# A change to a kernel

A Trainium2 kernel in Tile. Each change is traced through the code before it is run; then its result is given, and at the end why.

## The inputs

From the reference program:

~~~python
D_MODEL = 1024
BATCH = 1
SEQ = 1024
DEPTH = 2
CTX_LEN = 256
GRID_W = 64
EPS = 1e-6
NEG_INF = -1e30
GLA_HEADS = 6
GLA_DK = 32
GLA_DV = 64
GLA_LOWRANK = 16
GLA_TAU = 16.0
GLA_CHUNK = 16
ROPE_BASE = 10000.0
SC_WIDTH = 256
SC_GROUPS = 4
NA_HEADS = 6
NA_DH = 64
NA_WIN_ROWS = 8
NA_WIN_COLS = 16
FFN_DIM = 2816
GLA_QK = GLA_HEADS * GLA_DK
GLA_V = GLA_HEADS * GLA_DV
NA_W = NA_HEADS * NA_DH
MIX_WIDTH = GLA_V + SC_WIDTH + NA_W
IN_SPLIT = (GLA_QK, GLA_QK, GLA_V, GLA_LOWRANK, GLA_LOWRANK, GLA_V,
            SC_WIDTH, SC_WIDTH, SC_WIDTH, NA_W, NA_W, NA_W)
IN_WIDTH = 2 * GLA_QK + 2 * GLA_V + 2 * GLA_LOWRANK + 3 * SC_WIDTH + 3 * NA_W
kernel_name = "hybrid_gla_shortconv_natten_dit"
_drawn_inputs = setup_inputs
def setup_inputs(seed: int = 0) -> dict:
    key = jax.random.key(seed)
    ks = jax.random.split(key, 24)
    nrm = lambda k, shape, s: jax.random.normal(k, shape, jnp.float32) * s
    return {
        "x": nrm(ks[0], (BATCH, SEQ, D_MODEL), 1.0),
        "c": nrm(ks[1], (BATCH, D_MODEL), 1.0),
        "ctx": nrm(ks[2], (BATCH, CTX_LEN, D_MODEL), 1.0),
        "c_ctx": nrm(ks[3], (D_MODEL,), 1.0),
        "w_ada": nrm(ks[4], (DEPTH, D_MODEL, 6 * D_MODEL), 0.5 * D_MODEL ** -0.5),
        "b_ada": nrm(ks[5], (DEPTH, 6 * D_MODEL), 0.02),
        "norm_mix_g": 1.0 + nrm(ks[6], (DEPTH, D_MODEL), 0.05),
        "norm_ffn_g": 1.0 + nrm(ks[7], (DEPTH, D_MODEL), 0.05),
        "w_in": nrm(ks[8], (DEPTH, D_MODEL, IN_WIDTH), D_MODEL ** -0.5),
        "gla_wg2_fw": nrm(ks[9], (DEPTH, GLA_LOWRANK, GLA_QK), GLA_LOWRANK ** -0.5),
        "gla_bg_fw": nrm(ks[10], (DEPTH, GLA_QK), 0.02),
        "gla_wg2_bw": nrm(ks[11], (DEPTH, GLA_LOWRANK, GLA_QK), GLA_LOWRANK ** -0.5),
        "gla_bg_bw": nrm(ks[12], (DEPTH, GLA_QK), 0.02),
        "gla_norm_g": 1.0 + nrm(ks[13], (DEPTH, GLA_DV), 0.05),
        "sc_conv_w": nrm(ks[14], (DEPTH, 3, SC_WIDTH), 3 ** -0.5),
        "sc_conv_b": nrm(ks[15], (DEPTH, SC_WIDTH), 0.02),
        "na_rpb": nrm(ks[16], (DEPTH, NA_HEADS, 2 * NA_WIN_ROWS - 1, 2 * NA_WIN_COLS - 1), 0.02),
        "w_out": nrm(ks[17], (DEPTH, MIX_WIDTH, D_MODEL), MIX_WIDTH ** -0.5),
        "ffn_w_up": nrm(ks[18], (DEPTH, D_MODEL, 2 * FFN_DIM), D_MODEL ** -0.5),
        "ffn_conv_w": nrm(ks[19], (DEPTH, 3, 2 * FFN_DIM), 3 ** -0.5),
        "ffn_conv_b": nrm(ks[20], (DEPTH, 2 * FFN_DIM), 0.02),
        "ffn_w_down": nrm(ks[21], (DEPTH, FFN_DIM, D_MODEL), FFN_DIM ** -0.5),
        "final_norm_g": 1.0 + nrm(ks[22], (D_MODEL,), 0.05),
    }
def setup_inputs(seed=0):
    import zlib
    import numpy as np
    out = dict(_drawn_inputs(seed))
    spreads = {}
    factors = {'gla_wg2_fw': 2.91,
     'gla_bg_fw': 8.0,
     'gla_wg2_bw': 2.886,
     'gla_bg_bw': 8.0,
     'gla_norm_g': 6.475,
     'sc_conv_b': 8.0,
     'na_rpb': 64.0,
     'ffn_conv_b': 6.868,
     'norm_ffn_g': 2.9}
    for name, (base, spread) in spreads.items():
        noise = np.random.default_rng([zlib.crc32(name.encode()), seed]).standard_normal(out[name].shape)
        drawn = base * np.exp(spread * noise) if base else spread * noise
        out[name] = __import__('jax').numpy.asarray(drawn.astype(out[name].dtype))
    for name, factor in factors.items():
        out[name] = (out[name] * factor).astype(out[name].dtype)
    return out
~~~

## The kernel

This version passes the check below. Parts that the changes do not touch are left out, as marked.

~~~python
from contextlib import ExitStack
import numpy as np
import concourse.bass as bass
import concourse.tile as tile
from concourse import mybir
F32 = mybir.dt.float32
F32R = mybir.dt.float32r
U32 = mybir.dt.uint32
AF = mybir.ActivationFunctionType
ALU = mybir.AluOpType
P = 128
D = 1024
# ... lines 13 to 15 left out
T = NCTX + NLAT
NT = T // P
# ... lines 18 to 28 left out
L0, L1 = slice(NCTX, NCTX + HN), slice(NCTX + HN, T)
# ... lines 30 to 37 left out
PB_GNG = PB_BG + 3
PB_GFIN = PB_GNG + 1
NP_COLS = PB_GFIN + 8
# ... lines 41 to 50 left out
SB = 256
# ... lines 52 to 54 left out
def kernel_body(ctx, tc, A, n_layers=2):
    nc = tc.nc
    V, S, G, PE, SY = nc.vector, nc.scalar, nc.gpsimd, nc.tensor, nc.sync
    PSUM = bass.MemoryType.PSUM
    DRAM = bass.MemoryType.DRAM
# ... lines 60 to 64 left out
    pD = ctx.enter_context(tc.tile_pool(name="pD", bufs=1, space=DRAM))
    PS = {}
    def open_pool(name, side, bufs=1):
        return tc.alloc_tile_pool(name=name, bufs=bufs, side=side, reuse_waits="tile")
    def open_psum(**kinds):
        for key, bufs in kinds.items():
# ... lines 71 to 75 left out
    def bank(n=512):
        return PS["s"].tile([P, 512], F32, tag="s", name="sb_")[:, :n]
    def dbank():
        return PS["d"].tile([P, 512], F32, tag="d", name="db_")
    def const(name, shape, dt=F32):
        t = pc.tile(shape, dt, tag="c_" + name, name="c_" + name)
        SY.dma_start(out=t, in_=A[name])
# ... lines 83 to 88 left out
    prm = [const(f"prm{l}", [P, NP_COLS]) for l in range(n_layers)]
    nbg = [pc.tile([P, 3], F32, tag=f"nbg{l}", name=f"nbg{l}") for l in range(n_layers)]
    for l in range(n_layers):
        V.tensor_scalar(out=nbg[l], in0=prm[l][:, PB_BG:PB_BG + 3], scalar1=-1.0, scalar2=None, op0=ALU.mult)
    eps_t = pc.tile([P, 1], F32, tag="eps", name="eps")
    V.memset(eps_t, EPS)
    mod = [pc.tile([P, 48, 2], F32, tag=f"mod{l}", name=f"mod{l}") for l in range(n_layers)]
    am = [[pc.tile([P, 8, 2], F32, tag=f"am{l}_{i}", name=f"am{l}_{i}") for i in range(2)]
          for l in range(n_layers)]
    gf = pc.tile([P, 8], F32, tag="gf", name="gf")
    V.tensor_scalar(out=gf, in0=prm[n_layers - 1][:, PB_GFIN:PB_GFIN + 8], scalar1=-0.5, scalar2=None,
                    op0=ALU.mult)
# ... lines 101 to 108 left out
    def wunit(src, n=1024, pool=None):
        st = pW.tile([P, n], F32, tag="wst", name="wst", bufs=2)
        SY.dma_start(out=st, in_=src)
# ... lines 112 to 115 left out
        with tc.high_priority():
            S.activation(out=hi, in_=st, func=AF.Copy)
            V.tensor_tensor(out=lo, in0=st, in1=hi.bitcast(F32), op=ALU.subtract)
        return hi, lo
    def mm3(ps, whi, wlo, hhi, hlo, first, last):
        PE.matmul(ps, whi, hhi, start=first, stop=False)
        PE.matmul(ps, whi, hlo, start=False, stop=False)
        PE.matmul(ps, wlo, hhi, start=False, stop=last)
    cT = pc.tile([P, 46], F32, tag="cT", name="cT")
    SY.dma_start(out=cT, in_=A["cT"])
# ... lines 126 to 128 left out
    def ada_steps(l, j0, nj, bufs=2):
        gw = nj * 32
        acc, st = [], {}
        def load(k):
            st[k] = ada_pool[0].tile([P, 4 * gw], F32, tag="ada_w", name="ada_w", bufs=bufs)
            SY.dma_start(out=st[k], in_=A["w_ada"][l, k * P:(k + 1) * P, j0 * P:(j0 + nj) * P])
        def step(k):
# ... lines 136 to 141 left out
            ps = dbank() if "d" in PS else bank()
            for g in range(4):
                PE.matmul(ps[32 * g:32 * g + 32, :gw], cT[:, 2 * k:2 * k + 32], st[k][:, g * gw:(g + 1) * gw],
# ... lines 145 to 149 left out
            if k == KD - 1:
                pt = dbank() if "d" in PS else bank()
                for s in range(nj // 4):
                    PE.transpose(pt[:, s * P:(s + 1) * P], acc[0][:, s * P:(s + 1) * P], ident)
# ... lines 154 to 161 left out
    def ada_chain(l, j0s, nj):
        gw = nj * 32
        todo, st, acc = [(j0, k) for j0 in j0s for k in range(KD)], {}, {}
        def load(i):
            j0, k = todo[i]
            st[i] = ada_pool[0].tile([P, 4 * gw], F32, tag="ada_w", name="ada_w")
            SY.dma_start(out=st[i], in_=A["w_ada"][l, k * P:(k + 1) * P, j0 * P:(j0 + nj) * P])
        def step(i):
            j0, k = todo[i]
            ps = bank()
            for g in range(4):
                PE.matmul(ps[32 * g:32 * g + 32, :gw], cT[:, 2 * k:2 * k + 32], st[i][:, g * gw:(g + 1) * gw],
# ... lines 174 to 181 left out
            if k == KD - 1:
                pt = bank()
                for s in range(nj // 4):
                    PE.transpose(pt[:, s * P:(s + 1) * P], acc[j0][:, s * P:(s + 1) * P], ident)
# ... lines 186 to 197 left out
    def ada_scale(l, i, k0=0, k1=KD):
        jt = 8 if i == 0 else 32
        gp = PB_GMIX if i == 0 else PB_GFFN
        a = am[l][i][:, k0:k1]
        V.tensor_scalar(out=a, in0=mod[l][:, jt + k0:jt + k1, :], scalar1=1.0, scalar2=-0.5,
                        op0=ALU.add, op1=ALU.mult)
        V.tensor_tensor(out=a, in0=a, in1=prm[l][:, gp + k0:gp + k1][:, :, None].to_broadcast([P, k1 - k0, 2]),
                        op=ALU.mult)
    def rstd(pool, tb, after_ffn, nsq=2, nw=2):
        t0, n = tb
# ... lines 208 to 211 left out
        else:
            ms = dbank() if "d" in PS else bank()
        for e in range(2):
# ... lines 215 to 223 left out
            PE.matmul(ms[:, :n], ones, acc[:, :n], start=(e == 0), stop=(e == 1))
        y = pool.tile([P, 512], F32, tag="n_acc0", name="n_y")
        w = pool.tile([P, 512], F32, tag="n_acc1" if nw == 2 else "n_w", name="n_w", bufs=nw)
        S.activation(out=y[:, :n], in_=ms[:, :n], func=AF.Ln, bias=eps_t[:, 0:1])
        S.activation(out=y[:, :n], in_=y[:, :n], func=AF.Exp, scale=-0.5)
        S.activation(out=w[:, :n], in_=y[:, :n], func=AF.Square)
        V.scalar_tensor_tensor(out=w[:, :n], in0=ms[:, :n], scalar=EPS, in1=w[:, :n],
                               op0=ALU.add, op1=ALU.mult)
        V.scalar_tensor_tensor(out=w[:, :n], in0=w[:, :n], scalar=-3.0, in1=y[:, :n],
                               op0=ALU.add, op1=ALU.mult)
# ... lines 234 to 237 left out
            return
        pinned[0] = last_silu[0]
        with tc.issue_after(last_silu[0].ins):
            S.preload_act_table_set("natural_log_exp_and_others")
    def scaled(out, k, t0, n, g, w):
        V.scalar_tensor_tensor(out=out, in0=X[k][:, t0:t0 + n], scalar=g, in1=w[:, :n],
                               op0=ALU.mult, op1=ALU.mult)
    def modulated(pool, l, i, tb, w):
        t0, n = tb
        v = 1 if t0 == 0 else 0
        for k in range(KD):
            hh, hl = H[k]
            if pool is None:
                t = X[k][:, t0:t0 + n]
            elif k % 2 == 0:
                t2 = pool[k // 2 % 2].tile([P, T], F32, tag="f_v", name="n_t")
                t = t2[:, 0:512]
            else:
                t = t2[:, 512:NLAT]
            scaled(t[:, :n], k, t0, n, am[l][i][:, k, v:v + 1], w)
            sh = mod[l][:, (0 if i == 0 else 24) + k, v:v + 1]
            S.activation(out=hh[:, t0:t0 + n], in_=t[:, :n], func=AF.Identity, bias=sh)
            V.scalar_tensor_tensor(out=hl[:, t0:t0 + n], in0=t[:, :n], scalar=sh,
                                   in1=hh[:, t0:t0 + n].bitcast(F32), op0=ALU.add, op1=ALU.subtract)
    def in_proj_steps(l, ct, tbs, evac):
        whi, wlo = wunit(A["win"][l, ct])
        for tb in tbs:
            run_background(1)
            t0, n = tb
            ps = dbank()
            for k in range(KD):
                mm3(ps[:, :n], whi[:, k * P:(k + 1) * P], wlo[:, k * P:(k + 1) * P],
                    H[k][0][:, t0:t0 + n], H[k][1][:, t0:t0 + n], k == 0, k == KD - 1)
                if k < KD - 1:
                    yield n
            with tc.high_priority():
                evac(ps, t0, n)
            yield n
    def norm_in(pool, stats, l, tiles):
        pin_exp_ln()
        for k in range(KD):
            halloc(k)
        ws = [wunit(A["win"][l, ct]) for ct, _ in tiles]
        first = [None]
        def products(i, t0, n):
            (whi, wlo), evac = ws[i], tiles[i][1]
            ps = dbank()
            for k in range(KD):
                mm3(ps[:, :n], whi[:, k * P:(k + 1) * P], wlo[:, k * P:(k + 1) * P],
                    H[k][0][:, t0:t0 + n], H[k][1][:, t0:t0 + n], k == 0, k == KD - 1)
            with tc.high_priority():
                evac(ps, t0, n)
        for b, tb in enumerate(TB_NEXT):
            if b == 0:
                with tc.high_priority():
                    w = rstd(stats, tb, True)
            modulated(pool, l, 0, tb, w)
            for i in range(len(tiles)):
                if tb[0] > 0:
                    products(i, *tb)
                if i == 0 and b + 1 < len(TB_NEXT):
                    w = rstd(stats, TB_NEXT[b + 1], True)
    def in_proj(l, ct, tbs, evac):
        for _ in in_proj_steps(l, ct, tbs, evac):
            pass
    dense = []
    fn = [0]
    def fill(cols):
        while dense and (cols is None or cols > 0):
            try:
                n = next(dense[0])
                cols = None if cols is None else cols - n
            except StopIteration:
# ... lines 311 to 318 stand in the diff
        for name, src, shape, dt in (("wg", f"wg{l}", [P, 3, P], F32),
                                     ("smask", "smask", [P, TG[0][1]], F32), ("zmask", "zmask", [P, 4, 32], F32)):
            cst[name] = pA.tile(shape, dt, tag="gc_" + name, name="gc_" + name)
            SY.dma_start(out=cst[name], in_=A[src])
        vtok = pA.tile([P, NT, 384], F32, tag="vtok", name="vtok")
        cosT = pA.tile([P, NLAT], F32, tag="g_D0", name="g_cos")
        sinT = pA.tile([P, NLAT], F32, tag="g_St", name="g_sin")
        SY.dma_start(out=cosT, in_=A["cos"])
        SY.dma_start(out=sinT, in_=A["sin"])
        for i, ct in enumerate(T_QK):
            def ev_qk(ps, t0, n, i=i):
                raw = pB.tile([P, 512], F32, tag="p_raw", name="p_raw", bufs=2)
                S.activation(out=raw[:, :n], in_=ps[:, :n], func=AF.Copy, scale=qs1[:, i:i + 1])
                if t0 >= NCTX:
                    c0 = t0 - NCTX
                    sh = pB.tile([P, 512], F32R, tag="p_lo", name="p_lo", bufs=2).bitcast(F32)
                    V.stream_shuffle(sh[:, :n], raw[:, :n], [j ^ 1 for j in range(32)])
                    V.tensor_tensor(out=raw[:, :n], in0=raw[:, :n], in1=cosT[:, c0:c0 + n], op=ALU.mult)
# ... lines 337 to 342 stand in the diff
        ps = dbank()
        for k in range(KD):
            for i in range(2):
                for g, (t0, n) in enumerate(TG):
                    PE.matmul(ps[32 * g:32 * g + 32, :n], w[:, 32 * k:32 * k + 32],
                              H[k][i][:, t0:t0 + n].bitcast(F32),
                              start=(k == 0 and i == 0), stop=(k == KD - 1 and i == 1))
        for g, (t0, n) in enumerate(TG):
            S.activation(out=glr[32 * g:32 * g + 32, :n], in_=ps[32 * g:32 * g + 32, :n], func=AF.Copy)
        for i, ct in enumerate(T_V):
            def ev_v(ps, t0, n, i=i):
                raw = pB.tile([P, 512], F32, tag="p_raw", name="p_raw", bufs=2)
                S.activation(out=raw[:, :n], in_=ps[:, :n], func=AF.Copy)
                pt = bank()
                for s in range(n // P):
                    PE.transpose(pt[:, s * P:(s + 1) * P], raw[:, s * P:(s + 1) * P], ident)
# ... lines 359 to 373 stand in the diff
            S.activation(out=raw[:, :n], in_=ps[:, :n], func=AF.Copy)
            SY.dma_start(out=rd[l][p, :, t0:t0 + n], in_=raw[:, :n])
        return T_R[p], ev_r
    def log_sigmoid(pool, src, n, bias, tag):
        a = pool.tile([P, TG[0][1]], F32, tag=tag + "a", name=tag + "a")[:, :n]
        m = pool.tile([P, TG[0][1]], F32, tag=tag + "m", name=tag + "m")[:, :n]
        if bias is None:
            S.activation(out=a[:, :n], in_=src, func=AF.Abs)
            S.activation(out=m[:, :n], in_=src, func=AF.Relu, scale=-1.0)
        else:
            S.activation(out=a[:, :n], in_=src, func=AF.Abs, bias=bias[0])
            S.activation(out=m[:, :n], in_=src, func=AF.Relu, scale=-1.0, bias=bias[1])
# ... lines 386 to 397 stand in the diff
        bg = (prm[l][:, PB_BG + p:PB_BG + p + 1], nbg[l][:, p:p + 1])
        for g, (t0, n) in enumerate(TG):
            r = slice(32 * g, 32 * g + 32)
            fill(FZ)
            z = bank(n)
            PE.matmul(z, wgt[r, p, :], glr[r, :n], start=True, stop=True)
            m, a = log_sigmoid(pA, z, n, bg, "g_y")
            V.tensor_tensor(out=m[:, :n], in0=m[:, :n], in1=a[:, :n], op=ALU.add)
            V.tensor_tensor_scan(Pc[0:64, t0:t0 + n], smask[0:64, :n], m[0:64, :n], 0.0, ALU.mult, ALU.add)
            V.tensor_tensor_scan(Pc[64:128, t0:t0 + n][:, ::-1], smask[64:128, :n][:, ::-1],
                                 m[64:128, :n][:, ::-1], 0.0, ALU.mult, ALU.add)
        P3 = Pc.rearrange("p (t c) -> p t c", c=P)
        Rf = pA.tile([P, NT, 4], F32, tag="g_Rf", name="g_Rf")
        V.tensor_copy(out=Rf[0:64, :, 1:4], in_=P3[0:64, :, 31:127:32])
        V.tensor_copy(out=Rf[0:64, :, 0:1], in_=P3[0:64, :, 127:128])
        V.tensor_copy(out=Rf[64:128, :, 1:4], in_=P3[64:128, :, 32:128:32])
        V.tensor_copy(out=Rf[64:128, :, 0:1], in_=P3[64:128, :, 0:1])
        Ds = pA.tile([P, NT], F32, tag="g_Ds", name="g_Ds")
        V.memset(Ds[:, 0:1], 0.0)
        S.activation(out=Ds[0:64, 1:NT], in_=Rf[0:64, 0:NT - 1, 0], func=AF.Exp, scale=IT)
        S.activation(out=Ds[64:128, 1:3], in_=Rf[64:128, 0:2, 0][:, ::-1], func=AF.Exp, scale=IT)
        S.activation(out=Ds[64:128, 3:NT], in_=Rf[64:128, 3:NT, 0][:, ::-1], func=AF.Exp, scale=IT)
        D0 = pA.tile([P, P, NT], F32, tag="g_D0", name="g_D0")
        S.activation(out=D0, in_=Ds[:, None, :].to_broadcast([P, P, NT]), func=AF.Copy)
        qt, qr = QROWS[p]
        kt, kr = KROWS[p]
        def load2(tag, tile_i, row, t0, n):
            t = w256(tag, 2)
            for h in range(2):
                SY.dma_start(out=t[64 * h:64 * h + 64, :n], in_=qkd[l][tile_i, row:row + 64, t0:t0 + n])
            return t
        for t0 in range(0, T, SB):
            n, ti, nt = SB, t0 // P, SB // P
            kk = load2("g_k", kt, kr, t0, n)
            e = w256("g_e0", 2)
            G.tensor_tensor(out=e.rearrange("p (t c) -> p t c", c=P),
                            in0=Rf[:, ti:ti + nt, 0:1].to_broadcast([P, nt, P]),
                            in1=P3[:, ti:ti + nt, :], op=ALU.subtract)
            S.activation(out=e, in_=e, func=AF.Exp, scale=IT)
            V.tensor_tensor(out=e, in0=e, in1=kk, op=ALU.mult)
            fill(FS)
            pt = bank(n)
            for s in range(nt):
                PE.transpose(pt[:, s * P:(s + 1) * P], e[:, s * P:(s + 1) * P], ident)
            ket = w256("g_ket", 2)
            S.activation(out=ket, in_=pt, func=AF.Copy)
            fill(FS)
            u = bank(n)
            for s in range(nt):
                PE.matmul(u[:, s * P:(s + 1) * P], ket[:, s * P:(s + 1) * P],
                          vtok[:, ti + s, p * P:(p + 1) * P], start=True, stop=True)
            u3 = u.rearrange("p (t c) -> p c t", c=P)
            nf = min(nt, NT - 1 - ti)
            lo = 3 if ti == 2 else ti
            nb = ti + nt - lo
            s_hi = (2 if ti < 2 else 12) - lo
            for h in range(2):
                rf, rb = slice(32 * h, 32 * h + 32), slice(64 + 32 * h, 96 + 32 * h)
                c = slice(64 * h, 64 * h + 64)
                S.activation(out=St[rf, c, ti + 1:ti + 1 + nf], in_=u3[rf, c, 0:nf], func=AF.Copy)
                S.activation(out=St[rb, c, s_hi - nb + 1:s_hi + 1], in_=u3[rb, c, lo - ti:lo - ti + nb][:, :, ::-1],
                             func=AF.Copy)
        Sf = St.rearrange("p c s -> p (c s)")
        V.tensor_tensor_scan(Sf, D0.rearrange("p c s -> p (c s)"), Sf, 0.0, ALU.mult, ALU.add)
        for t0 in range(tbs[0][0], T, SB):
            n, ti, nt = SB, t0 // P, SB // P
            def r3(t, c=P):
# ... lines 465 to 470 stand in the diff
            for j in range(nt):
                sb = (1 if ti < 2 else 11) - ti - j
                G.tensor_copy(out=sw[64:128, j * P:(j + 1) * P], in_=St[64:128, :, sb])
            e0 = w256("g_e0", 2)
            P32 = Pb.rearrange("p (t c) -> p t c", c=32)
            G.tensor_tensor(out=r3(e0, 32), in0=P32, in1=P32[:, :, 15:16].to_broadcast([P, 4 * nt, 32]),
                            op=ALU.subtract)
            g0 = w256("g_g0")
            S.activation(out=g0, in_=e0, func=AF.Exp, scale=IT)
            S.activation(out=e0, in_=e0, func=AF.Exp, scale=-IT)
            k0 = w256("g_k0")
            V.tensor_tensor(out=k0, in0=e0, in1=kk, op=ALU.mult)
# ... lines 483 to 514 stand in the diff
            fill(FO)
            zp = bank(n)
            z4 = zp.rearrange("p (t g c) -> p t g c", g=4, c=32)
            xp = bank()
            x4 = xp.rearrange("p (t h c) -> p t h c", t=2, h=2)
            for s in range(nt):
                for c in range(4):
                    cs = slice(32 * c, 32 * c + 32)
                    PE.matmul(z4[cs, s], k0[:, s * P + 32 * c:s * P + 32 * c + 32], zq0[:, s, :, cs],
                              start=True, stop=True)
# ... lines 525 to 537 stand in the diff
                              zp.rearrange("p (t c) -> p t c", c=P))
            at = pA.tile([P, 2, 2, P], F32, tag="g_at", name="g_at", bufs=2)
            S.activation(out=at.rearrange("p t h c -> p (t h c)"), in_=xp, func=AF.Copy)
            for c in range(4):
                cs = slice(32 * c, 32 * c + 32)
                (V if c < 2 else G).tensor_tensor(out=at[cs, :, :, cs], in0=zdt[cs, :, 0:2], in1=zdt[cs, :, 2:4], op=ALU.add)
            fill(FO)
            op = bank(n)
            for s in range(nt):
                oc = slice(s * P, (s + 1) * P)
                PE.matmul(op[:, oc], sw[:, oc], qd[:, oc], start=(s == 0), stop=False, skip_group_check=True)
            for s in range(nt):
                oc = slice(s * P, (s + 1) * P)
                for h in range(2):
                    PE.matmul(op[64 * h:64 * h + 64, oc], vtok[:, ti + s, p * P + 64 * h:p * P + 64 * h + 64],
                              at[:, s, h, :], start=False, stop=True, skip_group_check=True)
            o_ = w256("g_o")
            S.activation(out=o_, in_=op, func=AF.Copy)
            sq = w256("g_sq")
            S.activation(out=sq, in_=op, func=AF.Square)
            fill(FO)
            ms = bank(n)
            PE.matmul(ms, bones, sq, start=True, stop=True)
            rt = w256("g_r", 2)
            SY.dma_start(out=rt, in_=rd[l][p, :, t0:t0 + n])
            m, a = log_sigmoid(pA, rt, n, None, "g_y")
            ex = w256("g_sq")
            S.activation(out=ex, in_=ms, func=AF.Ln, bias=eps_t[:, 0:1])
            V.scalar_tensor_tensor(out=ex, in0=ex, scalar=0.5, in1=a, op0=ALU.mult, op1=ALU.add)
            V.tensor_tensor(out=ex, in0=m, in1=ex, op=ALU.add)
            S.activation(out=ex, in_=ex, func=AF.Exp, scale=-1.0)
            V.scalar_tensor_tensor(out=o_, in0=o_, scalar=prm[l][:, PB_GNG:PB_GNG + 1], in1=rt,
                                   op0=ALU.mult, op1=ALU.mult)
            G.tensor_tensor(out=o_, in0=o_, in1=ex, op=ALU.mult)
            SY.dma_start(out=mixd[l][p, :, t0:t0 + n], in_=o_)
    def segs(tbs):
        return ((0, NCTX), (NCTX, NLAT)) if tbs[0][0] == 0 else ((NCTX, NLAT),)
    def conv_taps(v, src, w, tbs, off=0):
        for s0, n in segs(tbs):
            a = s0 + off
            V.scalar_tensor_tensor(out=v[:, s0 + 1:s0 + n], in0=src[:, a:a + n - 1], scalar=w[:, 0:1],
                                   in1=v[:, s0 + 1:s0 + n], op0=ALU.mult, op1=ALU.add)
            V.scalar_tensor_tensor(out=v[:, s0:s0 + n - 1], in0=src[:, a + 1:a + n], scalar=w[:, 2:3],
                                   in1=v[:, s0:s0 + n - 1], op0=ALU.mult, op1=ALU.add)
    def short_conv(l, j, pB, tbs, scv):
        cx = pB.tile([P, T], F32, tag="s_cx", name="s_cx")
        cv = pB.tile([P, T], F32, tag="s_cv", name="s_cv", bufs=2)
        scv.append(cv)
        w = prm[l][:, PB_SCW + 3 * j:PB_SCW + 3 * j + 3]
        bi = prm[l][:, PB_SCB + j:PB_SCB + j + 1]
        def ev_c(ps, t0, n):
            S.activation(out=cx[:, t0:t0 + n], in_=ps[:, :n], func=AF.Copy)
        def ev_x(ps, t0, n):
            V.tensor_tensor(out=cx[:, t0:t0 + n], in0=ps[:, :n], in1=cx[:, t0:t0 + n], op=ALU.mult)
            S.activation(out=cv[:, t0:t0 + n], in_=cx[:, t0:t0 + n], func=AF.Identity, scale=w[:, 1:2], bias=bi)
        def ev_b(ps, t0, n):
            V.tensor_tensor(out=cv[:, t0:t0 + n], in0=ps[:, :n], in1=cv[:, t0:t0 + n], op=ALU.mult)
        yield from in_proj_steps(l, T_SC + 3 * j, tbs, ev_c)
        yield from in_proj_steps(l, T_SC + 3 * j + 1, tbs, ev_x)
        conv_taps(cv, cx, w, tbs)
        yield from in_proj_steps(l, T_SC + 3 * j + 2, tbs, ev_b)
    nq = [pD.tile([3, 64, 2, 2, T], F32, tag=f"nq{l}", name=f"nq{l}") for l in range(n_layers)]
    nk = [pD.tile([2, 3, P, T], F32, tag=f"nk{l}", name=f"nk{l}") for l in range(n_layers)]
    nvd = [pD.tile([3, P, T], F32, tag=f"nvd{l}", name=f"nvd{l}") for l in range(n_layers)]
    def na_proj(l, p, pB):
        last = l == n_layers - 1
        def put(j, ps, t0, n):
            hi = pB.tile([P, 512], F32R, tag="p_hi", name="p_hi", bufs=2)
            lo = pB.tile([P, 512], F32R, tag="p_lo", name="p_lo", bufs=2)
            src, oh, ol = ps[:, :n], hi[:, :n], lo[:, :n]
            if j == 0 and t0 > 0:
                src = src.rearrange("p (r b c) -> p b r c", b=4, r=8)
                oh, ol = (o.rearrange("p (b r c) -> p b r c", b=4, r=8) for o in (oh, ol))
            if j == 0:
                S.activation(out=oh, in_=src, func=AF.Copy, scale=0.125)
                for b in range(4) if t0 > 0 else (slice(None),):
                    o, i, h = ((ol[:, b], src[:, b], oh[:, b]) if t0 > 0 else (ol, src, oh))
                    V.scalar_tensor_tensor(out=o, in0=i, scalar=0.125, in1=h.bitcast(F32),
                                           op0=ALU.mult, op1=ALU.subtract)
            else:
                S.activation(out=oh, in_=src, func=AF.Copy)
                V.tensor_tensor(out=ol, in0=src, in1=oh.bitcast(F32), op=ALU.subtract)
            for part, t in ((0, hi), (1, lo)):
                if j == 0:
                    for h in range(2):
                        SY.dma_start(out=nq[l][p, :, part, h, t0:t0 + n], in_=t[64 * h:64 * h + 64, :n].bitcast(F32))
                else:
                    SY.dma_start(out=nk[l][part, p, :, t0:t0 + n], in_=t[:, :n].bitcast(F32))
# ... lines 626 to 629 left out
        def ev_v(ps, t0, n):
            raw = pB.tile([P, 512], F32, tag="p_raw", name="p_raw", bufs=2)
            V.tensor_copy(out=raw[:, :n], in_=ps[:, :n])
            SY.dma_start(out=nvd[l][p, :, t0:t0 + n], in_=raw[:, :n])
# ... lines 634 to 636 left out
    def na_scores(out3, h, qb, ks, kview):
        PE.matmul(out3, qb[:, 0, h], kview(ks[h]), start=True, stop=False)
        PE.matmul(out3, qb[:, 1, h], kview(ks[h]), start=False, stop=True)
    def na_queries(l, p, pA, c0):
        qb = pA.tile([P, 2, 2, P], F32R, tag="a_q", name="a_q", bufs=4)
        for i in range(2):
            SY.dma_start(out=qb[64 * i:64 * i + 64].rearrange("r a h t -> r (a h) t").bitcast(F32),
                         in_=nq[l][p].rearrange("r a h t -> r (a h) t")[:, :, c0:c0 + P])
        return qb
    def na_softmax(pA, qb, ks, win):
# ... lines 647 to 650 left out
        sc = bank()
# ... lines 652 to 656 left out
        if win is not None:
# ... lines 658 to 660 left out
            for h in range(2):
                sl = bank(nl)
                na_scores(sl.rearrange("p (r c) -> p r c", c=w), h, qb, ks,
                          lambda t: t[:, NCTX:].rearrange("p (r c) -> p r c", c=GW)[:, r0:r0 + NROW, c0:c0 + w])
                V.tensor_tensor_reduce(out=bt[:, h], in0=sl, in1=bt[:, h], scale=1.0, scalar=-3e38,
                                       op0=ALU.add, op1=ALU.max, accum_out=m1[:, h:h + 1])
        context(1)
        if win is not None:
            V.scalar_tensor_tensor(out=nm, in0=m1, scalar=-1.0, in1=nm, op0=ALU.mult, op1=ALU.min)
        for h in range(2):
            S.activation(out=pcx[:, h * NCTX:(h + 1) * NCTX], in_=sc[:, h * NCTX:(h + 1) * NCTX], func=AF.Exp,
                         bias=nm[:, h:h + 1], accum_out=sm[:, h:h + 1])
        if win is not None:
            for h in range(2):
                S.activation(out=bt[:, h], in_=bt[:, h], func=AF.Exp, bias=nm[:, h:h + 1],
                             accum_out=sm[:, 2 + h:3 + h])
            V.tensor_tensor(out=sm[:, 0:2], in0=sm[:, 0:2], in1=sm[:, 2:4], op=ALU.add)
        V.reciprocal(out=sm[:, 0:2], in_=sm[:, 0:2])
        dg = pA.tile([P, 2, P], F32, tag="a_dg", name="a_dg", bufs=2)
        for h in range(2):
            G.tensor_scalar(out=dg[:, h], in0=ident, scalar1=sm[:, h:h + 1], scalar2=float(D), op0=ALU.mult, op1=ALU.mult)
        return pcx, dg
    def na_values(pA, pcx, dg, win, vt, vtc, o, rb):
        chunks = [[], []]
        if win is not None:
            bt, r0, c0, w = win
            w4 = 4 * w
            for h in range(2):
                b = bank()
                for i in range(3):
                    PE.transpose(b[:w4, i * P:(i + 1) * P], bt[:, h, i * w4:(i + 1) * w4], ident)
                pl = pA.tile([P, 3 * P], F32, tag=f"a_pl{h}", name=f"a_pl{h}")
                if h == 0:
                    S.activation(out=pl[:w4], in_=b[:w4, :3 * P], func=AF.Copy)
# ... lines 695 to 697 left out
        b = bank()
        for i in range(4):
            PE.transpose(b[:, i * P:(i + 1) * P], pcx[:, i * P:(i + 1) * P], ident)
        pc_ = pA.tile([P, 512], F32, tag="a_pc", name="a_pc")
        S.activation(out=pc_, in_=b, func=AF.Copy)
# ... lines 703 to 706 left out
        for h in range(2):
            PE.matmul(rb[64 * h:64 * h + 64, :], ones[:, 0:64], dg[:, h], start=True, stop=True)
        nch = len(chunks[0])
        for i in range(nch):
            for h in range(2):
                PE.matmul(o[64 * h:64 * h + 64, :], *chunks[h][i], start=(i == 0), stop=(i == nch - 1))
    def na_pair(l, p, pA, na0):
        last = l == n_layers - 1
        ks = []
        for h in range(2):
            t = pA.tile([P, T], F32R, tag="a_k", name="a_k", bufs=2)
            for i in range(2):
                SY.dma_start(out=t[64 * i:64 * i + 64].bitcast(F32), in_=nk[l][i, p, 64 * h:64 * h + 64])
            ks.append(t)
        vc = pA.tile([P, 16 * 32], F32, tag="a_vw", name="a_vw")[:, :NCTX]
        SY.dma_start(out=vc, in_=nvd[l][p, :, 0:NCTX])
        vtc = pA.tile([P, 2, P], F32, tag="a_vtc", name="a_vtc")
        b = bank()
        for i in range(2):
            PE.transpose(b[:, i * P:(i + 1) * P], vc[:, i * P:(i + 1) * P], ident)
        V.tensor_copy(out=vtc, in_=b[:, :2 * P].rearrange("p (i c) -> p i c", i=2))
        acc = [None]
        def values(i, sx, win, vt, src, view):
            if i == 0:
                acc[0] = bank()
            o, rb = acc[0][:, 0:2 * P], acc[0][:, 2 * P:4 * P]
            na_values(pA, *sx, win, vt, vtc, o[:, i * P:(i + 1) * P], rb[:, i * P:(i + 1) * P])
            if i == 1:
                t = view(na0) if p == 0 else src(pA.tile([P, SB], F32, tag="a_mx", name="a_mx"))
                S.activation(out=t, in_=src(rb), func=AF.Copy)
                V.tensor_tensor(out=t, in0=src(o), in1=t, op=ALU.mult)
                if p > 0:
                    hh, hl = view(H[5 + p][0]), view(H[5 + p][1])
                    S.activation(out=hh, in_=t, func=AF.Copy)
# ... lines 741 to 745 left out
        for cb in range(4):
# ... lines 747 to 749 left out
            SY.dma_start(out=vwf.rearrange("p (r c) -> p r c", c=w),
                         in_=nvd[l][p, :, NCTX:].rearrange("p (r c) -> p r c", c=GW)[:, :, c0:c0 + w])
            vt = pA.tile([P, 4, P], F32, tag="a_vt", name="a_vt", bufs=2)
            for hf in range(2):
# ... lines 754 to 756 left out
                SY.dma_start(out=bt, in_=A["bias_e"][l, p, hf, cb // 3] if w == 24 else A["bias_m"][l, p, hf, cb - 1])
# ... lines 758 to 760 left out
                if hf == 0:
                    b = bank()
                    for i in range(4):
                        PE.transpose(b[:4 * w, i * P:(i + 1) * P], vwf[:, 4 * w * i:4 * w * (i + 1)], ident)
# ... lines 765 to 769 left out
    def split_h(k, src, t0, n):
        S.activation(out=H[k][0][:, t0:t0 + n], in_=src, func=AF.Copy)
        V.tensor_tensor(out=H[k][1][:, t0:t0 + n], in0=src, in1=H[k][0][:, t0:t0 + n].bitcast(F32),
                        op=ALU.subtract)
    def add_x(ps, dt, l, g0, t0, n):
        v = 1 if t0 == 0 else 0
        return V.scalar_tensor_tensor(out=X[dt][:, t0:t0 + n], in0=ps, scalar=mod[l][:, g0 + dt, v:v + 1],
                                      in1=X[dt][:, t0:t0 + n], op0=ALU.mult, op1=ALU.add)
    def w_out_a(l, dt, tbs):
        whi, wlo = wunit(A["wouta"][l, dt], KA * P)
        for t0, n in tbs:
# ... lines 781 to 792 left out
        for t0, n in tbs:
# ... lines 794 to 800 left out
    xf = [pD.tile([KD, P, T], F32, tag=f"xf{l}", name=f"xf{l}") for l in range(n_layers)]
    gd = [pD.tile([FT, P, T], F32, tag=f"gd{l}", name=f"gd{l}") for l in range(n_layers)]
    def norm_up(l, stats, tbs):
        pin_exp_ln()
        sh = mod[l][:, 24:32, :]
        V.tensor_tensor(out=dsh, in0=sh[:, HK:KD, 0], in1=sh[:, 0:HK, 0], op=ALU.subtract)
        for t0, n in tbs:
            for k in range(KD):
                SY.dma_start(out=xf[l][k, :, t0:t0 + n], in_=X[k][:, t0:t0 + n])
# ... lines 810 to 813 left out
    def parts(dst, src, bias):
        hi, lo = dst
        if bias is None:
            S.activation(out=hi, in_=src, func=AF.Copy)
            V.tensor_tensor(out=lo, in0=src, in1=hi.bitcast(F32), op=ALU.subtract)
        else:
            S.activation(out=hi, in_=src, func=AF.Identity, bias=bias)
            V.scalar_tensor_tensor(out=lo, in0=src, scalar=bias, in1=hi.bitcast(F32),
# ... lines 822 to 835 left out
    raw = {}
    def up_load(l, i):
        for j in range(2):
            raw[i, j] = pW.tile([P, D], F32, tag="wst", name="wst", bufs=2)
            SY.dma_start(out=raw[i, j], in_=A["wup"][l, 2 * i + j])
    def split_w(hi, lo, src):
        with tc.high_priority():
            S.activation(out=hi, in_=src, func=AF.Copy)
            V.tensor_tensor(out=lo, in0=src, in1=hi.bitcast(F32), op=ALU.subtract)
        return hi, lo
    def up_unit(i, j, c0=0):
        hi = pW.tile([P, D], F32R, tag="whi", name="whi")
        lo = pW.tile([P, D], F32R, tag="wlo", name="wlo")
        split_w(hi[:, c0:], lo[:, c0:], raw[i, j][:, c0:])
        return hi, lo
    def conv(l, i, j, v, u, s0, n):
# ... lines 852 to 854 left out
        S.activation(out=v[:, s0:s0 + n], in_=u, func=AF.Identity, scale=w[:, 1:2], bias=bi)
        V.scalar_tensor_tensor(out=v[:, s0 + 1:s0 + n], in0=u[:, 0:n - 1], scalar=w[:, 0:1],
                               in1=v[:, s0 + 1:s0 + n], op0=ALU.mult, op1=ALU.add)
        V.scalar_tensor_tensor(out=v[:, s0:s0 + n - 1], in0=u[:, 1:n], scalar=w[:, 2:3],
                               in1=v[:, s0:s0 + n - 1], op0=ALU.mult, op1=ALU.add)
    def gate(l, i, v, t_lo):
        a, b = v[0][:, t_lo:], v[1][:, t_lo:]
        last_silu[0] = S.activation(out=a, in_=a, func=AF.Silu)
        V.tensor_tensor(out=a, in0=a, in1=b, op=ALU.mult)
        (G if i == FT - 1 else SY).dma_start(out=gd[l][i, :, t_lo:], in_=a)
# ... lines 865 to 901 left out
    def ffn_up(l, pU, Tt, tbs):
# ... lines 903 to 910 left out
        def product(ps, w, c0, b, first=True):
            hi, lo = w
            ks = B[b]
            for k, (bh, bl) in enumerate(ks):
                c = slice(c0 + k * P, c0 + (k + 1) * P)
                PE.matmul(ps, hi[:, c], bh, start=first and k == 0, stop=False, skip_group_check=True)
                PE.matmul(ps, hi[:, c], bl, start=False, stop=False, skip_group_check=True)
                PE.matmul(ps, lo[:, c], bh, start=False, stop=k == len(ks) - 1, skip_group_check=True)
        def copy_out(out, ps):
            with tc.high_priority():
                S.activation(out=out, in_=ps, func=AF.Copy)
# ... lines 922 to 924 left out
        def sums12(i):
            a, b = raw[i, 0], raw[i, 1]
# ... lines 927 to 931 left out
        def sums34(i, s):
            a, b = raw[i, 0], raw[i, 1]
# ... lines 934 to 939 left out
        def unit34(i):
            hi = pU.tile([P, D], F32R, tag="s34h", name="s34h")
            lo = pU.tile([P, D], F32R, tag="s34l", name="s34l")
            return split_w(hi, lo, raw[i, 0])
# ... lines 944 to 947 left out
        for tag, n, bufs in (("v1", T, 1), ("v0", T, 2), ("cb", NLAT, 1), ("ca", NLAT, 1 if ctx_too else 2), ("zt", HN, 1)):
# ... lines 949 to 1014 left out
    def ffn_down(l, pF, pX, tbs):
# ... lines 1016 to 1018 left out
        def g_in(f):
            pool = pF[f % 2]
            v = pool.tile([P, T], F32, tag="f_v", name="f_v")
            with tc.issue_after(came[KD // 2 if f == 1 else KD].ins) if f else ExitStack():
                d = SY.dma_start(out=v[:, t_lo:], in_=gd[l][f, :, t_lo:])
# ... lines 1024 to 1032 left out
            highs.append(S.activation(out=gh[:, t_lo:], in_=v[:, t_lo:], func=AF.Copy))
            V.tensor_tensor(out=gl[:, t_lo:], in0=v[:, t_lo:], in1=gh[:, t_lo:].bitcast(F32), op=ALU.subtract)
        def down(fs, ws):
            end = fs[-1] == FT - 1
            for t0, n in tbs[::-1] if not end else TB_END if l == n_layers - 1 else tbs_end:
                for dt in range(KD):
                    ps = bank()
# ... lines 1040 to 1046 left out
        for gi, fs in enumerate(groups):
            for fn_ in groups[gi:gi + 2] if gi == 0 else groups[gi + 1:gi + 2]:
# ... lines 1049 to 1056 left out
                if not X:
                    for k in range(KD):
                        xalloc(pX, k)
                        with tc.issue_after(came[0].ins):
                            came.append(SY.dma_start(out=X[k][:, t_lo:], in_=xf[l][k][:, t_lo:]))
# ... lines 1062 to 1074 left out
    def x_in(tb):
        t0, n = tb
        for k in range(KD):
            SY.dma_start(out=X[k][:, t0:t0 + n], in_=A["xT"][k, :, t0:t0 + n])
    xw = {}
    def x_mod(k, tb):
        t0, n = tb
# ... lines 1082 to 1084 left out
        V.scalar_tensor_tensor(out=xk, in0=xk, scalar=g, in1=xw[t0][:, :n], op0=ALU.mult, op1=ALU.mult)
        S.activation(out=hh, in_=xk, func=AF.Identity, bias=sh)
        V.scalar_tensor_tensor(out=hl, in0=xk, scalar=sh, in1=hh.bitcast(F32), op0=ALU.add, op1=ALU.subtract)
    aw = []
    def ada_load(k):
        w = pN.tile([P, KD, 2, P], F32, tag="ada_k", name="ada_k", bufs=3)
        for h in range(2):
            SY.dma_start(out=w[:, 4 * h:4 * h + 4], in_=A["w_ada0"][k, h])
        aw.append(w)
    def ada_k(k):
        w = aw[k]
        b = bank()
        ps, pt = b[:, :2 * P], b[:, 2 * P:2 * P + 4]
        for h in range(2):
            for g in range(4):
                kk = 4 * h + g
                PE.matmul(ps[32 * g:32 * g + 32, :], cT[:, 2 * kk:2 * kk + 32],
                          w[:, kk].rearrange("p s c -> p (s c)"), start=(h == 0), stop=(h == 1))
        acc = pN.tile([P, 2 * P], F32, tag="ada_a", name="ada_a", bufs=2)
        S.activation(out=acc, in_=ps, func=AF.Copy)
        for s in range(2):
            PE.matmul(pt[:, 2 * s:2 * s + 2], acc[:, s * P:(s + 1) * P], sel, start=True, stop=True)
        V.tensor_tensor(out=mod[0][:, k:2 * KD:KD, :], in0=pt.rearrange("p (s v) -> p s v", s=2),
                        in1=prm[0][:, PB_ADA + k:PB_ADA + 2 * KD:KD][:, :, None].to_broadcast([P, 2, 2]), op=ALU.add)
# ... lines 1109 to 1128 left out
        for p, (whi, wlo), (t0, n), ps in first:
            mm3(ps[:, :n], whi[:, k * P:(k + 1) * P], wlo[:, k * P:(k + 1) * P],
                H[k][0][:, t0:t0 + n], H[k][1][:, t0:t0 + n], k == 0, k == KD - 1)
    for l in range(n_layers):
        last = l == n_layers - 1
# ... lines 1134 to 1144 left out
        if l > 0:
            for k in range(KD):
                SY.dma_start(out=xd[k, :, NCTX:], in_=X[k][:, NCTX:])
# ... lines 1148 to 1152 left out
        if l == 0:
            evacs = [r_out(l, p, pB) for p in range(NR)]
            for p, _, (t0, n), ps in first:
# ... lines 1156 to 1159 left out
        pA = open_pool("pA", "left")
# ... lines 1161 to 1184 left out
        pA = open_pool("pNA", "left")
        t_lo = tbs[0][0]
        for p in range(3):
# ... lines 1188 to 1195 left out
            if p == 0:
                for k in range(2):
                    SY.dma_start(out=mx[k][:, t_lo:], in_=mixd[l][k, :, t_lo:])
# ... lines 1199 to 1202 left out
            if p == 0:
                mx.append(pB.tile([P, T], F32, tag="s_cx", name="mx2"))
                SY.dma_start(out=mx[2][:, t_lo:], in_=mixd[l][2, :, t_lo:])
# ... lines 1206 to 1215 left out
                for k in range(KD):
                    xalloc(pX, k)
                    SY.dma_start(out=X[k][:, t_lo:], in_=(A["xT"] if l == 0 else xd)[k][:, t_lo:])
# ... lines 1219 to 1265 left out
    for tb in TB_END:
        t0, n = tb
        with tc.high_priority():
            w = rstd(pNS, tb, True)
        per = NLAT // n
        for k0 in range(0, KD, per):
# ... lines 1272 to 1275 left out
            SY.dma_start(out=A["outT"][k0:k0 + per, :, t0 - NCTX:t0 - NCTX + n].rearrange("k p t -> p k t"), in_=t)
# ... lines 1277 to 1285 left out
def pack(inputs, n_layers=2):
# ... lines 1287 to 1311 left out
    L = n_layers
# ... lines 1313 to 1345 left out
    for l in range(L):
        pr = np.zeros((P, NP_COLS), f32)
        pr[:, PB_ADA:PB_ADA + 48] = _ft(g["b_ada"][l], 48)
        pr[:, PB_GMIX:PB_GMIX + 8] = _ft(g["norm_mix_g"][l], 8)
        pr[:, PB_GFFN:PB_GFFN + 8] = _ft(g["norm_ffn_g"][l], 8)
        pr[:, PB_FCW:PB_FCW + 132] = g["ffn_conv_w"][l].reshape(3, 44, P).transpose(2, 1, 0).reshape(P, 132)
        pr[:, PB_FCB:PB_FCB + 44] = _ft(g["ffn_conv_b"][l], 44)
        pr[:, PB_SCW:PB_SCW + 6] = g["sc_conv_w"][l].reshape(3, 2, P).transpose(2, 1, 0).reshape(P, 6)
        pr[:, PB_SCB:PB_SCB + 2] = _ft(g["sc_conv_b"][l], 2)
        bf, bb = g["gla_bg_fw"][l].reshape(3, 64), g["gla_bg_bw"][l].reshape(3, 64)
        pr[:, PB_BG:PB_BG + 3] = np.concatenate([bf, bb], axis=1).T
        pr[:, PB_GNG] = np.tile(g["gla_norm_g"][l], 2)
        pr[:, PB_GFIN:PB_GFIN + 8] = _ft(g["final_norm_g"], 8)
        A[f"prm{l}"] = pr
# ... lines 1360 to 1401 left out
~~~

## The check

Each version is built for the chip and then run in the instruction-level simulator with its race detector on. The run must end, and the outputs must be finite and agree with the reference within bounds. A version can fail by a data race, a semaphore race, a deadlock, NaN or inf, wrong values, a read of memory that it has not written, or a refusal by the build. The simulator fills memory that was never written with NaN and refuses most reads of bytes that still belong to an earlier tile. Tile gives a tile its slot at its first write; tiles of one tag take their slots in the order in which the code first writes them, while other ready work may be reordered; a deadlock over slots is found when the kernel is built. The race detector takes semaphore waits and drains, with what follows from them, as order. Queue order serves between TensorE's matmuls and transposes, except in the row-tile case below; on another engine it does not order a compute instruction's write after an earlier compute instruction's read, whatever the distance. It also counts as data races, when nothing orders them, two engines on one PSUM bank and 32-partition quadrant, reads included; two matmuls from different row tiles of one tiling mode into one bank and quadrant; and two Pool instructions in which different Q7 cores both read or both write the same 16 partitions, the cores being counted from each operand's start partition. A wait on an engine's compute instruction covers its earlier compute instructions. Most reads of SBUF or PSUM bytes last written under another tensor's name are refused, padding included.

## Change 1, to the kernel above

~~~diff
--- before.py
+++ after.py
@@ -311,8 +311,11 @@
                 dense.pop(0)
     mixd = [pD.tile([3, P, T], F32, tag=f"mixd{l}", name=f"mixd{l}") for l in range(n_layers)]
     qkd = [pD.tile([3, P, T], F32, tag=f"qkd{l}", name=f"qkd{l}") for l in range(n_layers)]
+    md = [pD.tile([3, P, 2, T], F32, tag=f"md{l}", name=f"md{l}") for l in range(n_layers)]
     rd = [pD.tile([3, P, T], F32, tag=f"rd{l}", name=f"rd{l}") for l in range(n_layers)]
     xd = pD.tile([KD, P, T], F32, tag="xd", name="xd")
+    QROWS = ((0, 0), (0, 64), (1, 0))
+    KROWS = ((1, 64), (2, 0), (2, 64))
     def gla_proj(l, pA, pB, tbs_q):
         glr = pA.tile([P, TG[0][1]], F32, tag="glr", name="glr")
         cst = {}
@@ -337,6 +340,15 @@
                     V.tensor_tensor(out=sh[:, :n], in0=sh[:, :n], in1=sinT[:, c0:c0 + n], op=ALU.mult)
                     V.tensor_tensor(out=raw[:, :n], in0=raw[:, :n], in1=sh[:, :n], op=ALU.add)
                 SY.dma_start(out=qkd[l][i, :, t0:t0 + n], in_=raw[:, :n])
+                for row in (0, 64):
+                    isk = (i, row) in KROWS
+                    pr = (KROWS if isk else QROWS).index((i, row))
+                    for d in range(2):
+                        b = d if isk else 1 - d
+                        for lev, c in ((0, 32), (1, 64)):
+                            src, dst = (t.rearrange("p (m b c) -> p m b c", b=2, c=c)[:, :, b] for t in
+                                        (raw[row:row + 64, :n], md[l][pr, 64 * d:64 * d + 64, lev, t0:t0 + n]))
+                            SY.dma_start(out=dst, in_=src)
             in_proj(l, ct, TB_ALL if (i > 0 or l < n_layers - 1) else TB_LAT, ev_qk)
         w = pA.tile([P, KD * 32], F32, tag="g_wglr", name="g_wglr")
         SY.dma_start(out=w, in_=A["wglr"][l])
@@ -359,15 +371,13 @@
                 V.tensor_copy(out=vtok[:, t0 // P:(t0 + n) // P, i * P:(i + 1) * P],
                               in_=pt[:, :n].rearrange("p (s c) -> p s c", c=P))
             in_proj(l, ct, TB_ALL, ev_v)
-        zq0 = pA.tile([P, 2, 4, P], F32, tag="zq0", name="zq0")
-        zq1 = pA.tile([P, 2, 2, P], F32, tag="zq1", name="zq1")
-        zq2 = pA.tile([P, 2, 2, P], F32, tag="zq2", name="zq2")
+        zq = [pA.tile([P, 2, 4, P], F32, tag=f"zq{i}", name=f"zq{i}") for i in range(2)]
         zd = [pA.tile([P, 2, 4, 32], F32, tag=f"zd{i}", name=f"zd{i}") for i in range(2)]
         St = pA.tile([P, P, NT], F32, tag="g_St", name="g_St")
         G.memset(St, 0.0)
-        for z in (zq0, zq1, zq2, *zd):
+        for z in (*zq, *zd):
             G.memset(z, 0.0)
-        return glr, cst, vtok, St, (zq0, zq1, zq2, zd)
+        return glr, cst, vtok, St, (zq, zd)
     def r_out(l, p, pool, tag="p_raw"):
         def ev_r(ps, t0, n):
             raw = pool.tile([P, 512], F32, tag=tag, name="p_raw", bufs=2)
@@ -386,12 +396,10 @@
         S.activation(out=a[:, :n], in_=a[:, :n], func=AF.Exp, scale=-1.0)
         S.activation(out=a[:, :n], in_=a[:, :n], func=AF.Ln, bias=1.0)
         return m, a
-    QROWS = ((0, 0), (0, 64), (1, 0))
-    KROWS = ((1, 64), (2, 0), (2, 64))
     IT = -1.0 / 16.0
     def gla_pair(l, p, pA, glr, cst, vtok, St, zz, tbs):
         wgt, smask, zmask = cst["wg"], cst["smask"], cst["zmask"]
-        zq0, zq1, zq2, zd = zz
+        zq, zd = zz
         def w256(tag, bufs=1):
             return pA.tile([P, SB], F32, tag=tag, name=tag, bufs=bufs)
         Pc = pA.tile([P, T], F32, tag="g_P", name="g_P")
@@ -465,6 +473,9 @@
                 return t.rearrange("p (t c) -> p t c", c=c)
             q = load2("g_q", qt, qr, t0, n)
             kk = load2("g_k", kt, kr, t0, n)
+            mm = pA.tile([P, 2, SB], F32, tag="g_m", name="g_m", bufs=2)
+            SY.dma_start(out=mm, in_=md[l][p, :, :, t0:t0 + n])
+            zq0 = zq[ti // nt % 2]
             Pb = Pc[:, t0:t0 + n]
             sw = w256("g_sw")
             G.tensor_copy(out=r3(sw)[0:64], in_=St[0:64, :, ti:ti + nt].rearrange("p c s -> p s c"))
@@ -483,32 +494,15 @@
             for g in range(4):
                 r = slice(32 * g, 32 * g + 32)
                 V.tensor_tensor(out=zq0[r, :, g, :], in0=r3(q)[r], in1=r3(g0)[r], op=ALU.mult)
-            e2 = w256("g_e2")
-            G.tensor_tensor(out=r3(e2, 64), in0=r3(Pb, 64),
+            ee = pA.tile([P, 2, SB], F32, tag="g_ee", name="g_ee")
+            G.tensor_tensor(out=r3(ee[:, 0], 64), in0=r3(Pb, 64),
                             in1=Rf.rearrange("p t j -> p (t j)")[:, 4 * ti + 1:4 * (ti + nt):2][:, :, None]
                             .to_broadcast([P, 2 * nt, 64]), op=ALU.subtract)
-            S.activation(out=e2, in_=e2, func=AF.Abs)
-            S.activation(out=e2, in_=e2, func=AF.Exp, scale=IT)
-            k2 = w256("g_k2")
-            V.tensor_tensor(out=k2, in0=e2, in1=kk, op=ALU.mult)
-            for g in range(4):
-                r = slice(32 * g, 32 * g + 32)
-                o = 32 if g < 2 else 0
-                V.tensor_tensor(
-                    out=zq2[r, :, g % 2, :].rearrange("p t (h c) -> p t h c", h=2)[:, :, :, o:o + 32],
-                    in0=q[r].rearrange("p (t h c) -> p t h c", h=2, c=64)[:, :, :, o:o + 32],
-                    in1=e2[r].rearrange("p (t h c) -> p t h c", h=2, c=64)[:, :, :, o:o + 32], op=ALU.mult)
-            e1 = w256("g_e1")
-            G.tensor_tensor(out=r3(e1), in0=P3[:, ti:ti + nt],
+            G.tensor_tensor(out=r3(ee[:, 1]), in0=P3[:, ti:ti + nt],
                             in1=Rf[:, ti:ti + nt, 2:3].to_broadcast([P, nt, P]), op=ALU.subtract)
-            S.activation(out=e1, in_=e1, func=AF.Abs)
-            S.activation(out=e1, in_=e1, func=AF.Exp, scale=IT)
-            k1 = w256("g_k1")
-            V.tensor_tensor(out=k1, in0=e1, in1=kk, op=ALU.mult)
-            for g in range(4):
-                r = slice(32 * g, 32 * g + 32)
-                c = slice(64, 128) if g < 2 else slice(0, 64)
-                V.tensor_tensor(out=zq1[r, :, g % 2, c], in0=r3(q)[r, :, c], in1=r3(e1)[r, :, c], op=ALU.mult)
+            S.activation(out=ee, in_=ee, func=AF.Abs)
+            S.activation(out=ee, in_=ee, func=AF.Exp, scale=IT)
+            V.tensor_tensor(out=mm, in0=ee, in1=mm, op=ALU.mult)
             qd = w256("g_qd")
             S.activation(out=qd, in_=Pb, func=AF.Exp, scale=IT)
             V.tensor_tensor(out=qd, in0=qd, in1=q, op=ALU.mult)
@@ -525,13 +519,17 @@
             for s in range(nt):
                 for c in range(4):
                     o = 64 * (c // 2)
-                    PE.matmul(x4[32 * c:32 * c + 32, s, :, o:o + 64], k2[:, s * P + 32 * c:s * P + 32 * c + 32],
-                              zq2[:, s, :, o:o + 64], start=True, stop=True)
+                    for h in range(2):
+                        r = slice(64 * (c % 2) + 32 * h, 64 * (c % 2) + 32 * h + 32)
+                        PE.matmul(x4[32 * c:32 * c + 32, s, h, o:o + 64], mm[r, 0, s * P + 32 * c:s * P + 32 * c + 32],
+                                  mm[r, 0, s * P + o:s * P + o + 64], start=True, stop=True)
             for s in range(nt):
                 for c in range(2):
                     o = 64 * (1 - c)
-                    PE.matmul(x4[64 * c:64 * c + 64, s, :, o:o + 64], k1[:, s * P + 64 * c:s * P + 64 * c + 64],
-                              zq1[:, s, :, o:o + 64], start=True, stop=True)
+                    for h in range(2):
+                        r = slice(64 * c + 32 * h, 64 * c + 32 * h + 32)
+                        PE.matmul(x4[64 * c:64 * c + 64, s, h, o:o + 64], mm[r, 1, s * P + 64 * c:s * P + 64 * c + 64],
+                                  mm[r, 1, s * P + o:s * P + o + 64], start=True, stop=True)
             zdt = zd[ti // nt % 2]
             V.copy_predicated(zdt.rearrange("p t g c -> p t (g c)"),
                               zmask.bitcast(U32).rearrange("p g c -> p (g c)")[:, None, :].to_broadcast([P, nt, P]),
~~~

### Trace

1. The diff, hunk by hunk.
- Hunk 1: new DRAM tile `md[l]`, `[3, P, 2, T]`; `QROWS`/`KROWS` move up.
- Hunk 2: `ev_qk` adds 8 DMAs per evacuation from `raw` into `md`.
- Hunk 3: `zq0/zq1/zq2` become two `[P,2,4,P]` tiles `zq[0]`, `zq[1]`.
- Hunk 4: old `QROWS`/`KROWS` removed; `zz` unpacks as `zq, zd`.
- Hunk 5: new tile `mm` (tag `g_m`, `[P,2,256]`, 2 slots) loaded from `md`; `zq0` alternates by `ti // nt % 2`.
- Hunk 6: `e2,e1,k2,k1` replaced by `ee` (tag `g_ee`), then `mm *= ee`.
- Hunk 7: the matmuls into `x4` (bank `xp`) split by `h` and contract over 32-partition slices `mm[r]`.

2. Who writes `md`? For each (i,row) the pair is in exactly one list: (0,0),(0,64),(1,0) in `QROWS`, (1,64),(2,0),(2,64) in `KROWS`, so `.index` always finds it. For pair `pr`, direction half d, level c: k fills block `b = d`, q fills `b = 1 - d`. With d=0, c=32: k in columns 0-31 of each 64, q in 32-63. With d=1 the reverse. Together they cover each 2c block, and each element is named once. n of 256 or 512 divides by 128, so the rearrange holds; the block lists themselves are left out. Runs are 128 or 256 bytes, with 64 rows by at most 8 runs per DMA, far below the descriptor limit. Both sides are F32, so the SP queue needs no cast.

3. Last layer: is any read part unwritten? Tile i=0 uses `TB_LAT`, so the q blocks of pairs 0 and 1 are not written for columns 0-255. The read `md[l][p, :, :, t0:t0 + n]` sits in `for t0 in range(tbs[0][0], T, SB)`, the loop in which `load2("g_q", ...)` reads the same column range of `qkd` tile 0, which is written by the same `ev_qk` calls. The value of `tbs` is left out. The `md` reads need exactly those evacuations plus those of tiles 1 and 2, which run over `TB_ALL`, so coverage of `md` equals coverage of `qkd`.

4. The extra readers of `raw` (tag `p_raw`, 2 slots) are DMAs traced on the tile, so its release follows them. For data they wait only on the writers of `raw`, which forms no cycle.

5. `zq`: both tiles are cleared by `G.memset(z, 0.0)` before use. ti runs 0,2,4,6,8, giving `zq[0],zq[1],zq[0],zq[1],zq[0]`. Each trip writes `zq0[r, :, g, :]` only, so the zero blocks stay zero in both.

6. Space per partition in `pA`. Before: zq0 4096 + zq1 2048 + zq2 2048 + e2,k2,e1,k1 4×1024 = 12288 bytes. After: 2×4096 + `g_m` 2×2048 + `g_ee` 2048 = 14336. Growth is 2048 bytes; the total cannot be formed from the printed lines.

7. `ee` and `mm`. Two Pool writes fill `ee[:, 0]` and `ee[:, 1]`, all operands starting at partition 0, so each Q7 core keeps its own 16 partitions. `Rf` columns `4*ti+1 : 4*(ti+nt) : 2` give 4 entries = `2*nt`. `Abs` and `Exp` run in place over both halves. `V.tensor_tensor(out=mm, in0=ee, in1=mm)` has both inputs at partition 0, shapes `[128,2,256]`. Removed with the old block: the DVE writes of `k2,zq2,k1,zq1`, and so the separate waits that PE had before the level-32 group and before the level-64 group. One wait on the single `mm` multiply now precedes all the new matmuls.

8. Values, level 32, s=0. c=0: r = 0-31 (h=0), 32-63 (h=1), the forward half; stationary columns 0-31 hold k; moving columns 0-63 hold k then q. Output columns 0-31 get k·k, columns 32-63 get k·q. c=1: r = 64-95, 96-127, backward; stationary 32-63 hold k; moving 0-31 q, 32-63 k. The k·k part lands at `x4[cs, s, h, cs]`, the diagonal block, which was zero before. It is copied into `at` and then overwritten by `tensor_tensor(out=at[cs, :, :, cs], in0=zdt..., in1=zdt...)`, which does not read `at`. Level 64, c=0: stationary columns 0-63 (k), moving 64-127 (q); c=1 mirrored. The arithmetic matches the old version.

9. `start=True` on each matmul clears written-bits, not data, and nothing accumulates in `xp`. All 512 columns are written on all four quadrants: level 32 covers columns `o:o+64` of its own half, level 64 the other half, for both h and both s. The copy `in_=xp` reads no unwritten byte.

10. Legality of operands: stationary and moving both start at `r.start` in {0,32,64,96}; outputs start at 0,32,64,96 (M=32) or 0,64 (M=64). The kernel's `PE.matmul(z, wgt[r, p, :], glr[r, :n], ...)` shows a 32-row contraction form, and the Trainium skill, page "TensorE: Matmul & The Clock Gate", says the tile position is taken from the operands' start partitions at 0/32/64/96, which these meet.

11. Do different row tiles now write one bank and quadrant? `xp = bank()` is one `[P,512]` F32 tile, 2048 bytes, one bank. Level 32, s=0:
- c=0,h=0: row tile 0, quadrant 0, columns 0-63.
- c=0,h=1: row tile 32, quadrant 0, columns 128-191.
- c=1,h=0: row tile 64, quadrant 1; h=1: row tile 96, quadrant 1.
- c=2: row tiles 0 then 32, quadrant 2; c=3: 64 then 96, quadrant 3.
The last trip (s=1, c=3) repeats the pattern at columns 320-383 and 448-511. Both of each pair are 32×32 tiles, the same tiling mode. Before the change each contracted over all 128 partitions, one row tile.

12. What orders the h=0 and h=1 matmuls? They are adjacent on PE, read the same `mm` tile, ready since one DVE instruction, and write disjoint columns, so no data dependency lies between them. Nothing but queue order remains, and the check does not accept queue order across row tiles. The Trainium skill, page "PSUM — Partial Sum Buffer", states that different row tiles cannot use one bank at once, that software must keep them apart, and that disjoint columns in one bank and quadrant still collide. The same TensorE page has row-tiled matmuls starting a few nanoseconds apart. The passing row-tiled case escapes through `z = bank(n)`, a fresh tile for each g; the new loop over h has no such line. The conflict stands.

13. Level 64 has it too: c=0 writes quadrants 0-1 from row tiles 0 and 32; c=1 writes quadrants 2-3 from row tiles 64 and 96, both in the 32×64 mode.

14. Weighing. Coverage of `md`, values and operand rules closed; the 2 KiB of growth leaves a small chance of a build refusal, and a builder check on row tiles is not shown by any printed line. The bank conflict of step 12 does not depend on the schedule and is met on the first trip of the second block loop in layer 0, pair 0. The forecast is a data race on the PSUM bank `xp`.

Verdict before the run: it fails with a data race (chance of passing: 5 in 100).

### Result

The version failed with a data race.

~~~text
PsumBankConflict: PSUM bank conflict (core 0): PE WRITE(sb__1848) and the earlier PE WRITE(sb__1848) both use PSUM bank 0, partitions 0-31, and nothing orders them: the earlier instruction is PE instruction #914 and engine PE is only synchronized with PE instructions through #894. PSUM collision: two Tensor Engine matmuls from different row tiles (stationary operands at SBUF partitions 0 and 32, tiling mode 32x32) write the same PSUM bank quadrant (partitions 0-31 and 0-31) without ordering. The PE array runs different row tiles of one tiling mode concurrently; on trn2 this is NRT error 1004 (PSUM_COLLISION) at 4 or more fp32 columns per matmul and silently wrong sums at 1-2 columns.
Prior Instruction I-1857 :  PE Matmult out=[dt.float32@sb__1848_set:[[512, 32], [1, 64]]] in=[dt.float32@g_m_1803_set:[[512, 32], [1, 64]], dt.float32@g_m_1803_set:[[512, 32], [1, 32]]] start_tensor_calc=True stop_tensor_calc=True tile_size=(32, 32) tile_position=(0, 0) 
Current Instruction I-1858 :  PE Matmult out=[dt.float32@sb__1848_set+128:[[512, 32], [1, 64]]] in=[dt.float32@g_m_1803_set+16384:[[512, 32], [1, 64]], dt.float32@g_m_1803_set+16384:[[512, 32], [1, 32]]] start_tensor_calc=True stop_tensor_calc=True tile_size=(32, 32) tile_position=(32, 0) 
~~~

## Trying a fix

Steps 11 and 12 found it: I-1857 is level 32, s=0, c=0, h=0 at tile_position (0, 0); I-1858 is h=1 at (32, 0), offset +128. Both write sb__1848, bank 0, partitions 0-31. Level 64 (step 13) needs the same cure: one bank per h.

~~~diff
--- before.py
+++ after.py
@@ -510,6 +510,5 @@
             zp = bank(n)
             z4 = zp.rearrange("p (t g c) -> p t g c", g=4, c=32)
-            xp = bank()
-            x4 = xp.rearrange("p (t h c) -> p t h c", t=2, h=2)
+            at = pA.tile([P, 2, 2, P], F32, tag="g_at", name="g_at", bufs=2)
             for s in range(nt):
                 for c in range(4):
@@ -517,24 +516,23 @@
                     PE.matmul(z4[cs, s], k0[:, s * P + 32 * c:s * P + 32 * c + 32], zq0[:, s, :, cs],
                               start=True, stop=True)
-            for s in range(nt):
-                for c in range(4):
-                    o = 64 * (c // 2)
-                    for h in range(2):
+            for h in range(2):
+                xp = r3(bank(n))
+                for s in range(nt):
+                    for c in range(4):
+                        o = 64 * (c // 2)
                         r = slice(64 * (c % 2) + 32 * h, 64 * (c % 2) + 32 * h + 32)
-                        PE.matmul(x4[32 * c:32 * c + 32, s, h, o:o + 64], mm[r, 0, s * P + 32 * c:s * P + 32 * c + 32],
+                        PE.matmul(xp[32 * c:32 * c + 32, s, o:o + 64], mm[r, 0, s * P + 32 * c:s * P + 32 * c + 32],
                                   mm[r, 0, s * P + o:s * P + o + 64], start=True, stop=True)
-            for s in range(nt):
-                for c in range(2):
-                    o = 64 * (1 - c)
-                    for h in range(2):
+                for s in range(nt):
+                    for c in range(2):
+                        o = 64 * (1 - c)
                         r = slice(64 * c + 32 * h, 64 * c + 32 * h + 32)
-                        PE.matmul(x4[64 * c:64 * c + 64, s, h, o:o + 64], mm[r, 1, s * P + 64 * c:s * P + 64 * c + 64],
+                        PE.matmul(xp[64 * c:64 * c + 64, s, o:o + 64], mm[r, 1, s * P + 64 * c:s * P + 64 * c + 64],
                                   mm[r, 1, s * P + o:s * P + o + 64], start=True, stop=True)
+                S.activation(out=at[:, :, h], in_=xp, func=AF.Copy)
             zdt = zd[ti // nt % 2]
             V.copy_predicated(zdt.rearrange("p t g c -> p t (g c)"),
                               zmask.bitcast(U32).rearrange("p g c -> p (g c)")[:, None, :].to_broadcast([P, nt, P]),
                               zp.rearrange("p (t c) -> p t c", c=P))
-            at = pA.tile([P, 2, 2, P], F32, tag="g_at", name="g_at", bufs=2)
-            S.activation(out=at.rearrange("p t h c -> p (t h c)"), in_=xp, func=AF.Copy)
             for c in range(4):
                 cs = slice(32 * c, 32 * c + 32)
~~~

Within each tiling mode, every quadrant of each h bank now has one row tile, and both copies fill all of `at`. Levels 32 and 64 still meet from different row tiles, but in different modes. One more bank allocation per trip should form no cycle, since each copy needs only its own matmuls. The main remaining risk is that mode boundary, followed by faults later in the run that the first one hid. Chance of passing: 82 in 100.

The patched version passed the check.

The run confirms the repair in the simulator; the patched version was not run on a chip. The patch cures the fault: each `h` has its own bank, so within one tiling mode no two row tiles write the same bank and quadrant there, and no order between them is needed. It keeps the whole change. It gives up adjacent issue of the two `h` products and the single copy of `xp`. "each copy needs only its own matmuls" is too narrow: the first also waits for a `g_at` slot. The check found no other fault.

## Why change 1 failed

The rule comes from the message and from the Trainium skill's page "PSUM — Partial Sum Buffer": different row tiles of one tiling mode must not write one bank and quadrant without ordering, and software has to supply that order. Before the change, each of these products contracted over all 128 partitions, so one row tile wrote all of `xp`. Matmuls of the two tiling modes still share quadrants 1 and 2 from different row tiles; the check counts one mode only, and on a chip this is not run. The failing version would harm a chip: at 64 columns the skill page gives error 1004.

The trace in hindsight. Steps 11 and 12 decided it. Step 8 is false in one clause: the diagonal block `x4[cs, s, h, cs]` was not zero before the change. The old level-32 matmul contracted `k2` with `zq2` over all 128 partitions, and `zq2` held q in columns 0-31 of each 64 on the backward rows and in columns 32-63 on the forward rows, so the diagonal block received a k·q product of the other direction. The error has no effect on the outcome, since `at[cs, :, :, cs]` is overwritten in both versions.

The result settles the doubts of step 14: the 2048 extra bytes fit and the build accepted the row-tiled matmuls, since the simulator ran. Steps 2 and 3 rested on left-out lines (the block lists, `tbs`); the patched version keeps the `md` writes and reads unchanged, and its pass bears out the coverage and the values of step 8 that reach the output, in the simulator. The level-64 conflict of step 13 was not reached in the failing version's run, and the patched version no longer has it.

To carry over. When a matmul over 128 partitions is split into matmuls over 32-partition slices, list for each one its row tile and its output bank and quadrant. Two row tiles of one tiling mode on the same bank and quadrant can collide even with disjoint columns, and PE queue order does not separate them; a separate bank or quadrant, or a real wait between them, does.
